# A change to a kernel

A Trainium2 kernel in raw Bass. Each change is traced through the code before it is run; then its result is given, and at the end why.

## The inputs

From the reference program:

~~~python
D_MODEL = 1024
BATCH = 1
SEQ = 256
DEPTH = 1
GRID_W = 64
MEM_LEN = 256
HG_HEADS = 8
HG_DIM = 128
HG_WIDTH = HG_HEADS * HG_DIM
HG_CHUNK = 64
NA_HEADS = 8
NA_DIM = 64
NA_WIDTH = NA_HEADS * NA_DIM
NA_KH = 8
NA_KW = 16
CA_HEADS = 4
CA_DIM = 128
CA_WIDTH = CA_HEADS * CA_DIM
N_BRANCH = 3
D_FF = 2816
CONV_W = 3
EPS = 1e-6
F_FLOOR = 1e-12
MASK_NEG = -1e30
IN_SIZES = (HG_WIDTH,) * 5 + (NA_WIDTH,) * 3 + (CA_WIDTH,) + (D_MODEL,) * N_BRANCH
IN_COLS = sum(IN_SIZES)
DEPTH_2 = 2
N_MIXERS = 2
N_RWKV_LAYERS = (DEPTH_2 + 1) // 2
N_GMLP_LAYERS = DEPTH_2 // 2
N_MEM = 256
RWKV_HEAD = 64
RWKV_HEADS = D_MODEL // RWKV_HEAD
LORA_DECAY = 64
LORA_AAA = 64
LORA_GATE = 160
GN_EPS = 64e-5
GMLP_CHUNK = 128
GMLP_WIDTH = 2 * D_MODEL
GMLP_GROUP_DIM = 128
GMLP_GROUPS = GMLP_WIDTH // GMLP_GROUP_DIM
XATTN_HEADS = 4
XATTN_HEAD_DIM = D_MODEL // XATTN_HEADS
RMS_EPS = 1e-6
_drawn_inputs = setup_inputs
def setup_inputs(seed=0):
    out = dict(first_inputs(seed))
    for name, value in second_inputs(seed + 1).items():
        if name != "x":
            out[name + "_2"] = value
    return out
def setup_inputs(seed=0):
    import zlib
    import numpy as np
    out = dict(_drawn_inputs(seed))
    spreads = {}
    factors = {'norm_mix': 3.487,
     'hg_gnorm': 4.847,
     'na_rpb': 3.557,
     'mem_norm': 8.0,
     'conv_b': 5.129,
     'mem_norm_2': 6.436,
     'xattn_norm_2': 8.0,
     'rwkv_w1_2': 4.467,
     'rwkv_w2_2': 4.595,
     'rwkv_k_k_2': 3.447,
     'rwkv_ln_b_2': 8.0,
     'gmlp_v_norm_2': 6.969,
     'ffn2_norm_2': 3.661,
     'gmlp_b_s_2': 2.883}
    for name, (base, spread) in spreads.items():
        noise = np.random.default_rng([zlib.crc32(name.encode()), seed]).standard_normal(out[name].shape)
        drawn = base * np.exp(spread * noise) if base else spread * noise
        out[name] = __import__('jax').numpy.asarray(drawn.astype(out[name].dtype))
    for name, factor in factors.items():
        out[name] = (out[name] * factor).astype(out[name].dtype)
    return out
~~~

## The kernel

This version passes the check below. Parts that the changes do not touch are left out, as marked.

~~~python
from contextlib import ExitStack
import numpy as np
import concourse.bass as bass
from concourse import mybir
F32 = mybir.dt.float32
F32R = mybir.dt.float32r
I32 = mybir.dt.int32
ALU = mybir.AluOpType
ACT = mybir.ActivationFunctionType
AX = mybir.AxisListType.X
P = 128
D = 1024
KT = D // P
T = 256
TB = T // P
# ... lines 16 to 20 left out
NA_H, NA_D, NA_COLS, NA_WIN = 8, 64, 64, 16
# ... lines 22 to 32 left out
BANKS = 4
# ... lines 34 to 59 left out
C_RESET = 128 * len(CONSTS) + 64 * len(FOLDED)
C_WINDOW = C_RESET + T
N_CONST = C_WINDOW + NA_COLS
# ... lines 63 to 71 stand in the diff
MIX_BEHIND = (0, 1), (2,), (3, 4), (5, 6), (7,)
SEG, BLK = {}, {}
_seg = _blk = 0
for _name, _banks, _blocks in SEGMENTS:
    SEG[_name], BLK[_name] = _seg, _blk
# ... lines 77 to 79 left out
OPERAND = {n: i for i, n in enumerate(
    ["mem", "mix0", "hg", "merged", "ffn0", "ffn1", "mem2", "rw_k", "rw_w", "rw_a", "rw_g", "rw_r", "lora", "rw_v",
     "rw_o", "x0", "ffn2", "ffn3", "mix2", "gm0", "gm1", "x1", "ffn4"])}
MIXED = {"rw_k": 2, "rw_w": 1, "rw_a": 4, "rw_g": 5, "rw_r": 0, "rw_v": 3}
NORM = {n: i for i, n in enumerate(
    ["mem", "mix0", "ffn0", "mem2", "ffn1", "mix1", "x0", "ffn2", "ffn3", "mix2", "x1", "ffn4", "fin2"])}
LATE = ("mem", "ffn0", "ffn1", "x0", "ffn2", "ffn3", "mix2", "x1", "ffn4")
PLAIN = {n: i for i, n in enumerate(n for n in NORM if n not in LATE)}
# ... lines 88 to 98 stand in the diff
""".split()
class Bag:
    pass
class Half:
    def __init__(self, whole, part):
        self.whole, self.part = whole, part
    def __getitem__(self, at):
        rows, cols = at
        first, last = cols.start or 0, FP if cols.stop is None else cols.stop
        k = first // T
        if k == (last - 1) // T:
            c = (2 * k + self.part) * T + first % T
            return self.whole[rows, c:c + last - first]
        assert first % T == last % T == 0
        pairs = self.whole[rows, 2 * first:2 * last].rearrange("p (k a t) -> p k a t", a=2, t=T)
# ... lines 114 to 132 left out
        def both(name, pages=1):
# ... lines 134 to 149 left out
        t.pages, t.page_r = both("pages", N_PAGES)
        t.page = [t.pages[:, i * FP:(i + 1) * FP] for i in range(N_PAGES)]
# ... lines 152 to 159 left out
        t.ps = ctx.enter_context(nc.psum_tensor("ps", [P, 8, 512], F32))
# ... lines 161 to 185 left out
def tiles(ap, n=KT):
    return ap.rearrange("p (n t) -> p n t", n=n)
def load_program(sp, a, t, s):
    def load(n, slot, first=False):
# ... lines 190 to 200 left out
    load(1, 1, first=True)
    sp.dma_start(t.x[:], a.x_t).then_inc(s["x_in"], 16)
    sp.dma_start(t.const[:, P:N_CONST], a.consts[:, P:N_CONST]).then_inc(s["consts_in"], 16)
    def bias(n):
        row, h = n // NA_H, n % NA_H
        part = slice(NA_COLS * (1 - row % 2), NA_COLS * (2 - row % 2))
        dst = t.page[14 + row // 2][part, :].rearrange("p (h r c) -> p h r c", h=NA_H, r=4)
        sp.dma_start(dst[:, h], a.bias_window(h, row)).then_inc(s["bias_rest" if row // 2 else "bias_in"], 16)
# ... lines 209 to 219 left out
    for q in range(4):
        c = slice(q * 512, (q + 1) * 512)
        sp.wait_ge(s["norm_out"], KT * (len(PLAIN) - 1) + 2 * q + 2)
        sp.dma_start(a.out[:, c], t.h[:, c]).then_inc(s["out_done"], 16)
def tensor_program(pe, t, s):
    ps = t.ps
# ... lines 226 to 230 left out
    def idle_products(bank, count, fresh=True):
# ... lines 232 to 237 left out
    def bank_free(n):
        if not isinstance(n, int) or n >= BANKS:
            pe.wait_ge(s["u_evac"], n - (BANKS - 1))
    def up_piece(n, bank, b, hf, act, name=None, at_=None):
# ... lines 242 to 252 left out
        mm.then_inc(s["piece_done"], 1)
    def token_piece(n, bank, b, hf, act, name=None):
# ... lines 255 to 264 left out
        mm.then_inc(s["piece_done"], 1)
    def token_pair_piece(n, b, p, act):
# ... lines 267 to 275 left out
        mm.then_inc(s["piece_done"], 1)
# ... lines 277 to 279 left out
    def up_block(n, bank, b, act, name=None, between=lambda: None):
# ... lines 281 to 284 left out
    def wide_block(n, bank, b, name=None, between=lambda: None):
        bank_free(n + 1)
        for hf in range(2):
            if hf:
                between()
            wh, wl = piece(b, hf)
            for run in ((0, 1), (2, 3)) if name and hf else (range(4),):
                for part in range(2):
                    for kk in run:
                        k = 4 * hf + kk
                        if part == 0:
                            operand_part(name, k)
                        for j in range(2):
                            cols = slice(kk * 256 + j * P, kk * 256 + (j + 1) * P)
                            if part == 0:
                                mm = pe.matmul(ps[:, bank + j, :], wh[:, cols], t.norm_r[:, 2 * k * T:2 * (k + 1) * T],
                                               start=k == 0, stop=False, skip_group_check=True)
                            else:
# ... lines 303 to 308 stand in the diff
    def half_project(seg, act, first, count=2):
        for n in range(first, first + count):
            bank_free(SEG[seg] + n)
# ... lines 312 to 317 left out
            mm.then_inc(s["piece_done"], 1)
    def project(seg, act, first=0, n=4, groups=1, token=False, name=None):
        n0, b0 = SEG[seg] + first, BLK[seg] + first
        body = token_block if token else up_block
        if groups > 1:
            with pe.Fori(0, groups) as i:
                for k in range(n):
                    body(i * n + (n0 + k), (n0 + k) % BANKS, At(i * n + (b0 + k), b0 + k), act)
            return
        for k in range(n):
            body(n0 + k, (n0 + k) % BANKS, b0 + k, act, None if k else name)
# ... lines 329 to 334 left out
        parts, bank = norm_partial(t, name), 6 if name == "mem2" else 4
# ... lines 336 to 344 left out
    norm_parts = (t.sq_r, t.h_r)
    def ffn(f, seg, name):
        n, b = SEG[seg], BLK[seg]
        def down(step, blk, buf):
            pe.wait_ge(s["hidden_ready"], step + (f * FIT + 1))
            hid = hidden_parts(t, buf)
            for k in range(2):
# ... lines 352 to 355 left out
                mm.then_inc(s["piece_done"], 1)
# ... lines 357 to 363 left out
        pe.wait_ge(s["norm_var"], NORM[name] + 1)
        pe.wait_ge(s["zero_row"], 1)
        for bank in range(4, 8):
# ... lines 367 to 380 left out
        pe.wait_ge(s["hidden_ready"], (f + 1) * FIT)
# ... lines 382 to 389 left out
        pe.sem_inc(s["piece_done"], 2)
    def swiglu(f, seg, name):
# ... lines 392 to 415 left out
        pe.wait_ge(s["norm_var"], NORM[name] + 1)
        for p in range(HT):
            w = piece(b + 2 * FIT + p // 2, p % 2)
            if p == 0:
                pe.wait_ge(s["hidden_ready"], f * FIT + FIT - 2)
            if p == 4:
                pe.wait_ge(s["hidden_ready"], (f + 1) * FIT)
            quarter = 4 * p // HT
            if 4 * p % HT == 0 and quarter >= 2:
                pe.wait_ge(s["x_up"], 4 * f + quarter - 1)
            cut = (4 * p + 3) // HT * HT
            if 4 * p < cut:
                down_part(w, range(4 * p, cut))
                if cut // HT >= 2:
                    pe.wait_ge(s["x_up"], 4 * f + cut // HT - 1)
# ... lines 431 to 436 left out
            mm.then_inc(s["piece_done"], 1)
    def attention(head, between, ahead):
        def scores(heads):
            made = [(g, head(g)) for g in heads]
            for g, a in made:
                if a.ready:
                    pe.wait_ge(s["u_evac"], a.ready)
# ... lines 444 to 459 left out
        def mix(heads):
            made = [(g, head(g)) for g in heads]
            for g, a in made:
                if a.mix_ready:
                    pe.wait_ge(s["u_evac"], a.mix_ready)
# ... lines 465 to 531 left out
        at_ = WOVEN + k // 2
# ... lines 533 to 574 left out
        at_ = step_block(i)
# ... lines 576 to 646 left out
    pe.sem_inc(s["piece_done"], 1)
# ... lines 648 to 672 left out
    def turn_tokens(q):
# ... lines 674 to 680 left out
        for c in range(4):
            made = ps[:, 4 + q % 2, c * P:(c + 1) * P]
# ... lines 683 to 709 left out
    def joint_matrices(g, left):
        bank = 4 * (g % 2) + 2
        for u, par, tok, e in chunk_units(g):
            made = ps[rows[par], bank + e, :].rearrange("p (k n) -> p k n", k=2)[:, :, u * CH:(u + 1) * CH]
# ... lines 714 to 746 left out
    def invert_z(g):
        bank, y, inv = 4 * (g % 2) + 2, rw_product(t, g), rw_inverse(t, g)
        for u in range(4):
            for first in range(2):
                for turned in range(2):
                    for par, e in ((0, first), (1, 1 - first)):
                        across = rows[1 - par]
                        at_, x = (4 * e + u) * CH, e * 512 + 256 + u * CH
                        made, kept = y[across, at_:at_ + CH], inv[across, x:x + CH]
# ... lines 756 to 760 left out
        bank, y, inv = 4 * (g % 2) + 2, rw_product(t, g), rw_inverse(t, g)
# ... lines 762 to 783 left out
    def next_level(g0, before, lv, second=invert_z, fill=lambda: None):
# ... lines 785 to 790 left out
        for g in (g0, g0 + 1):
            pe.wait_ge(s["rw_zt_sb"], inv_at(g, before) + 1)
            pe.wait_ge(s["rw_y_sb"], inv_at(g, lv) + 1)
            pe.sem_inc(s["rw_pass"], 1)
# ... lines 795 to 822 left out
        at_ = b * D + scan_col(c, e)
        return slice(at_, at_ + CH)
    def rhs_at(n_, c):
        at_ = n_ * P + c % 4 // 2 * CH
# ... lines 827 to 883 left out
        at_ = c % 2 * T + n_ * CH
# ... lines 885 to 906 left out
    pe.wait_ge(s["rw_t_sb"], 12)
# ... lines 908 to 943 left out
    pe.wait_ge(s["rw_std"], 1)
    idle_products(4, 30)
    project("rw_o", (t.page_r[10], t.page_r[7]), name="rw_o")
# ... lines 947 to 953 stand in the diff
                    mm = pe.matmul(ps[:, memory_bank(i, "score", h), qb * 256:(qb + 1) * 256], t.page[0][:, cols + qb * P:cols + (qb + 1) * P],
                                   t.page[14][:, cols:cols + T], start=c == 0, stop=c == 1)
            mm.then_inc(s["att_scores"], 1)
# ... lines 957 to 965 left out
        def mix(h):
# ... lines 967 to 971 left out
                    at_ = mb * D + h * XA_D + c * P
                    mm = pe.matmul(ps[:, memory_bank(i, "out", h), c * T:(c + 1) * T], t.page[15][:, at_:at_ + P],
                                   memory_turned(t, h)[:, mb * T:(mb + 1) * T], start=mb == 0, stop=mb == TB - 1)
# ... lines 975 to 987 stand in the diff
        scores(3)
        for h in range(1, XA_H):
            turn(h)
            mix(h - 1)
        mix(XA_H - 1)
        for k in range(4):
            n = SEG[f"xo{i}"] + k
            bank_free(n)
            for hf in range(2):
# ... lines 997 to 1004 left out
                                      [t.page_r[q][:, c * T:(c + 1) * T] for q in (2, 1)],
                                      start=c == 0 and j == 0, stop=c == KT - 1)
                mm.then_inc(s["piece_done"], 1)
# ... lines 1008 to 1014 stand in the diff
                  start=b == 0, stop=True, skip_group_check=True)
    norm_sum("mix2")
    for first in range(0, 8, 2):
        token_pair("gm_v", norm_parts, first)
# ... lines 1019 to 1021 left out
    def mix_pair(q):
# ... lines 1023 to 1026 left out
            pe.wait_ge(s["gm_mixed"], q - 3)
        for j in range(4):
            g, b = 2 * q + j // 2, j % 2
            mm = pe.matmul(ps[:, 4 + q % 4, j * P:(j + 1) * P],
# ... lines 1031 to 1041 stand in the diff
        bank_free(n)
        for k4 in range(4):
            w = piece(b + k4 // 2, k4 % 2)
            for j in range(2):
# ... lines 1046 to 1053 left out
            mm.then_inc(s["piece_done"], 1)
    memory_attention(1, "x1")
    swiglu(4, "ffn4", "ffn4")
# ... lines 1057 to 1065 left out
        self.number, self.first = number, first
# ... lines 1067 to 1079 left out
    page = HIDDEN_PAGES[min(f, 2)][k // 4]
    return t.page_r[page][:, k % 4 * 2 * T:(k % 4 + 1) * 2 * T]
def hidden_pair(t, f, st):
    page = HIDDEN_PAGES[min(f, 2)][st // 2]
# ... lines 1084 to 1094 left out
def norm_partial(t, name):
    return t.page[7][:, 0:2 * T] if name in ("mem", "mem2") else t.work[:, 2 * T:4 * T]
def final_partial(t, q):
# ... lines 1098 to 1103 stand in the diff
    return t.page[7][:, 2 * T:3 * T]
HG_STEPS = [(level, hh) for level in ("same", 64, *LEVELS, 128) for hh in range(2)]
BLOCK_STEPS = (0, 1, 2, 4, 5, 7, 8, 10, 12, 13, 15)
# ... lines 1107 to 1115 left out
def split_pair(t, first, second, m):
    base = t.pages[:, first:first + m]
    return bass.AP(tensor=base.tensor, offset=base.offset,
                   ap=[list(base.ap[0]), [2 * m, 512 // m], [second - first + m, 2], [1, m]])
def strided_pair(t, first, second):
    base = t.pages[:, first:first + 1]
# ... lines 1122 to 1193 left out
    x, h, seg = t.x[:, :], t.h[:, :], SEG
    low = Half(t.norm[:, :], 1)
# ... lines 1196 to 1216 left out
def scalar_program(act, a, t, s):
    ps = t.ps
# ... lines 1219 to 1221 left out
    def high(b, halves=(0, 1)):
        b0 = block0(b) + AHEAD
        if isinstance(b, int) and b0 >= N_BLK:
            return
        b = b + AHEAD
        act.wait_ge(s["raw_in"][b0 % 2], (b0 // 2 + 1) * 16 if isinstance(b, int) else b * 8 + (16 - b0 % 2 * 8))
        for hf in halves:
            if not isinstance(b, int) or b0 >= 2:
                act.wait_ge(s["piece_done"], b * 2 + (hf - 3))
            f(t.wh[(2 * b0 + hf) % PIECE_SLOTS][:], t.raw[b0 % 2][:, hf * 1024:(hf + 1) * 1024],
              ACT.Copy).then_inc(s["high_done"], 1)
    def highs(seg, first=0, n=4):
        for k in range(n):
            high(BLK[seg] + first + k)
    def operand_high(name, src, dst, ready, width=512):
        for q in range(4):
            c = slice(q * width, (q + 1) * width)
            ready(q)
            f(dst[:, c], src[:, c], ACT.Copy).then_inc(s["op_high"], 1)
    def operand_quarter(name, src, dst, q, ready=None):
        c = slice(q * 512, (q + 1) * 512)
        act.wait_ge(s[ready or name], q + 1)
        f(dst[:, c], src[:, c], ACT.Copy).then_inc(s["op_high"], 1)
    def norm_squares(name, dst, halves=(0, 1)):
        i = NORM[name]
        src, (sem, first, step), _, _ = norms[name]
        if i:
            act.wait_ge(s["norm_part"], 2 * i)
        for hf in halves:
            act.wait_ge(sem, first + step * hf)
            c = slice(hf * 1024, (hf + 1) * 1024)
            f(dst[:, c], src[:, c], ACT.Square).then_inc(s["norm_sq"], 1)
    def log_root(dst, src, scale, col, var_read):
        f(dst, src, ACT.Ln, scale=scale, bias=t.stat[:, col:col + 1]).then_inc(s[var_read], 1)
    def norm_root(name):
# ... lines 1257 to 1259 left out
        act.wait_ge(s["norm_var"], NORM[name] + 1)
        f(t.rstd[:], t.rstd[:], ACT.Exp, scale=-0.5).then_inc(s["norm_std"], 1)
        if name in OPERAND and name not in LATE:
            operand_high(name, norms[name][3], NORM_HIGH(t, name),
                         lambda q: act.wait_ge(s["norm_out"], KT * PLAIN[name] + 2 * (q + 1)))
    def joint_root(name):
# ... lines 1266 to 1274 left out
        act.wait_ge(s["norm_var"], NORM["mem2"] + 1)
        f(mem2_rstd(t), mem2_rstd(t), ACT.Exp, scale=-0.5).then_inc(s["norm_std"], 1)
        act.wait_ge(s["norm_var"], NORM[name] + 1)
        f(log2, var, ACT.Ln, scale=1.0 / D, bias=eps).then_inc(s["fin_log2"], 1)
        act.wait_ge(s["fin_logs"], 1)
        f(t.rstd[:], log2, ACT.Exp, scale=-0.5).then_inc(s["norm_std"], 1)
# ... lines 1281 to 1285 left out
    def late_quarter(name, q):
        src, (sem, first, step), gain, _ = norms[name]
        act.wait_ge(sem, first + step // 2 * (q - 1))
        for k in (2 * q, 2 * q + 1):
            c = slice(k * T, (k + 1) * T)
            ins = f(t.sq_r[:, c], src[:, c], ACT.Copy, scale=par(t, gain[0], gain[1] + k))
# ... lines 1292 to 1310 left out
    def take(n, bank, b, dst, func=ACT.Copy):
        act.wait_ge(s["piece_done"], b * 2 + 2)
        src = ps[:, bank, :]
# ... lines 1314 to 1319 stand in the diff
            f(page[:, tb * D + col:tb * D + col + 512], ps[:, (n + tb) % BANKS, :], ACT.Copy).then_inc(s["u_evac"], 1)
    def take_run(seg, page, first=0, n=4, func=ACT.Copy):
        for k in range(n):
# ... lines 1323 to 1325 left out
    def take_groups(seg, page0, first, groups, func=ACT.Copy):
        n0, b0 = SEG[seg] + first, BLK[seg] + first
        with act.Fori(0, groups) as i:
            for k in range(4):
                b = At(i * 4 + (b0 + k), b0 + k)
                high(b)
                take(None, (n0 + k) % BANKS, b,
                     t.pages[:, bass.ds(i * FP + (page0 * FP + k * 512), 512)], func)
    def take_tokens(seg, region, width, first=0, n=4, func=ACT.Copy):
        for k in range(n):
            high(BLK[seg] + first + k)
            dst = region.rearrange("p (b c) -> p b c", b=TB)[:, :, k * 256:(k + 1) * 256]
            take(SEG[seg] + first + k, (SEG[seg] + first + k) % BANKS, BLK[seg] + first + k, dst, func)
    def attention(scale, dst, between, ahead):
# ... lines 1340 to 1350 left out
        def turned(g):
# ... lines 1352 to 1354 left out
            to, made = (x.rearrange("p (n q) -> p n q", q=P) for x in (att_turned(t, g), ps[:, 6, :]))
            f(to, made[:, :, ::-1] if g < NA_H else made, ACT.Copy).then_inc(s["att_turned_sb"], 1)
        def out_high(g, heads):
            act.wait_ge(s["att_out"], g + heads)
            f(dst(g)[0], ps[:, 7, 0:T], ACT.Copy).then_inc(s["att_high"], heads)
# ... lines 1360 to 1379 left out
    for q in range(4):
# ... lines 1381 to 1386 left out
        if q == 1:
            act.wait_ge(s["first_in"], 16)
            f(t.wh[0][:], t.raw[0][:, 0:1024], ACT.Copy).then_inc(s["high_done"], 1)
# ... lines 1390 to 1400 left out
    act.wait_ge(s["norm_var"], 1)
    f(mem2_rstd(t), mem2_rstd(t), ACT.Exp, scale=-0.5).then_inc(s["norm_std"], 1)
# ... lines 1403 to 1408 left out
    for k in range(2):
# ... lines 1410 to 1412 left out
        act.wait_ge(s["piece_done"], 2 * (BLK["mem_v"] + k) + 2)
        act.wait_ge(s["u_evac"], n)
# ... lines 1415 to 1418 left out
        ins.then_inc(s["u_evac"], 1)
    def take_sigmoids(at_):
# ... lines 1421 to 1423 left out
        act.wait_ge(s["piece_done"], b * 2 + 2)
        f(t.page[11 + d][:, c], ps[:, n % BANKS, :], ACT.Sigmoid)
        f(t.page[2 + d][:, c], ps[:, n % BANKS, :], ACT.Sigmoid, scale=-1.0).then_inc(s["u_evac"], 1)
    def log(dst, src):
        act.preload_act_table_set("natural_log_exp_and_others")
        f(dst, src, ACT.Ln).then_inc(s["hg_log"], 1)
    for at_ in range(8):
# ... lines 1431 to 1436 left out
    for at_ in (12, 13):
# ... lines 1438 to 1446 left out
        page, k = (t.page[4], t.page[8], t.page[9], t.page[2])[at_ // 4 - 6], at_ % 4
# ... lines 1448 to 1472 left out
    def take_scores(i):
# ... lines 1474 to 1488 left out
        else:
            for par, rows in enumerate(halves):
                dst = t.page[14][rows, hh * 1024:(hh + 1) * 1024].rearrange("p (n c) -> p n c", c=P)
# ... lines 1492 to 1515 left out
        at_ = step_block(i)
# ... lines 1517 to 1563 left out
    def ffn(fi, seg, prev=None):
# ... lines 1565 to 1577 left out
        def two_steps(i, first=False):
# ... lines 1579 to 1611 left out
        two_steps(0, first=True)
# ... lines 1613 to 1616 left out
    def conv_crossed(st, k, half, first=False):
# ... lines 1618 to 1621 left out
        f(tiles(conv_in(t, k, half), 2), ps[:, 2 * half:2 * half + 2, T:2 * T], ACT.Copy).then_inc(s["conv_cross"], 1)
# ... lines 1623 to 1639 left out
    def swiglu(fi, seg, prev=None, first=3, then=None):
# ... lines 1641 to 1678 left out
    def blocks(seg, page, first, n=1):
        take_run(seg, page[:, first * 512:], first, n)
    def memory_values(first, n=2):
# ... lines 1682 to 1697 left out
    act.wait_ge(s["piece_done"], 2 * BLK["lora"] + 3)
# ... lines 1699 to 1706 left out
    def take_read(k):
        n = SEG["rw_r"] + k
        act.wait_ge(s["piece_done"], 2 * (BLK["rw_r"] + 1 + k) + (1 if k == 0 else 2))
        f(t.page[7][:, k * 512:(k + 1) * 512], ps[:, n % BANKS, :], ACT.Copy).then_inc(s["u_evac"], 1)
# ... lines 1711 to 1727 left out
    act.wait_ge(s["rw_cum"], 1)
    act.preload_act_table_set("natural_log_exp_and_others")
    f(t.page[3], t.page[3], ACT.Exp, scale=-RATE).then_inc(s["rw_exp"], 1)
    f(t.page[11], t.page[2], ACT.Exp, scale=RATE).then_inc(s["rw_exp"], 1)
    f(t.page[2], t.page[2], ACT.Exp, scale=-RATE).then_inc(s["rw_exp"], 1)
    highs("rw_r", 3, 1)
    take_read(2)
    for q in range(4):
        c = slice(q * 512, (q + 1) * 512)
        act.wait_ge(s["rw_kkfloor"], q + 1)
        f(t.page[13][:, c], t.page[13][:, c], ACT.Ln).then_inc(s["rw_kkln"], 1)
    for q in range(4):
        c = slice(q * 512, (q + 1) * 512)
        act.wait_ge(s["rw_kkln"], q + 1)
        f(t.page[13][:, c], t.page[13][:, c], ACT.Exp, scale=-0.5).then_inc(s["rw_kkvar"], 1)
# ... lines 1743 to 1745 left out
    act.wait_ge(s["piece_done"], 2 * BLK["lora2"] + 2)
    act.wait_ge(s["rw_kkn"], 1)
    f(t.page[13][:, 0:1024].rearrange("p (a b) -> p a b", a=2), ps[:, 4:6, :], ACT.Copy)
    f(t.page[13][:, 1024:].rearrange("p (a b) -> p a b", a=2), ps[:, 6:8, :], ACT.Copy).then_inc(s["lora_out"], 1)
    mixed_high("rw_v")
    memory_values(1, 1)
    for q in range(4):
        c = slice(q * 512, (q + 1) * 512)
        act.wait_ge(s["rw_bonus_sum"], q + 1)
        f(t.page[0][:, c], ps[:, 4 + q, :], ACT.Copy).then_inc(s["rw_bonus_sb"], 1)
    highs("mem2_v", 1, 2)
    take_pair(SEG["mem2_v"] + 1, BLK["mem2_v"] + 1, t.page[15], 512)
    def take_turned(first, n):
        for q in range(first, first + n):
            dst = (t.page[5], t.page[6], t.page[1])[q // 4]
            b, half = q % 4 // 2, q % 2
            act.wait_ge(s["rw_t"], q + 1)
            f(dst[:, b * D + half * 512:b * D + (half + 1) * 512], ps[:, 4 + q % 2, :], ACT.Copy).then_inc(s["rw_t_sb"], 1)
# ... lines 1764 to 1768 left out
    def plain(made, g, bank, col, page):
        act.wait_ge(s[made], g + 1)
        f(group(page, g).rearrange("p (e n) -> p e n", e=2), ps[:, bank:bank + 2, col:col + 256],
          ACT.Copy).then_inc(s["rw_plain"], 1)
# ... lines 1773 to 1777 left out
    def take_product(g, lv):
        act.wait_ge(s["rw_y"], inv_at(g, lv) + 1)
        f(rw_product(t, g), ps[:, g % 2, :], ACT.Copy).then_inc(s["rw_y_sb"], 1)
# ... lines 1781 to 1784 left out
    def take_last(g0):
        for g in (g0, g0 + 1):
            bank = 4 * (g % 2) + 2
            act.wait_ge(s["rw_z"], inv_at(g, len(LEVELS) - 2) + 1)
            f(rw_inverse(t, g).rearrange("p (e k c n) -> p k c e n", e=2, k=2, c=2)[:, 1],
              ps[:, bank:bank + 2, 0:256].rearrange("p c (e n) -> p c e n", e=2), ACT.Copy).then_inc(s["rw_zt_sb"], 1)
# ... lines 1791 to 1815 left out
    for n_ in range(NCH):
# ... lines 1817 to 1821 left out
        f(rw_rhs(t)[:, 256:512].rearrange("p (e n) -> p e n", e=2), ps[:, 2:4, n_ * P:(n_ + 1) * P],
          ACT.Copy, scale=-1.0).then_inc(s["rw_rhs_sb1"], 1)
        act.wait_ge(s["rw_u1"], n_ + 1)
        f(used_pairs(t, po, b, 1), made_pairs(t, po, 1), ACT.Copy).then_inc(s["rw_u_sb1"], 1)
# ... lines 1826 to 1829 left out
    for q in range(4):
# ... lines 1831 to 1835 left out
        if q:
            operand_quarter("rw_o", t.page[7], t.page_r[10], q - 1, "rw_out")
    operand_quarter("rw_o", t.page[7], t.page_r[10], 3, "rw_out")
    act.dma_start(t.page[5], a.bias_rows).then_inc(s["rows_in"], 16)
    act.dma_start(t.page[9], a.mix_weights).then_inc(s["rows_in"], 16)
    highs("rw_o", n=3)
    def memory_heads(i):
# ... lines 1843 to 1850 left out
        def turned(h):
            act.wait_ge(s["att_turned"], g0 + h + 1)
            f(memory_turned(t, h), ps[:, memory_bank(i, "turned", h), :], ACT.Copy).then_inc(s["att_turned_sb"], 1)
        def out(h):
            act.wait_ge(s["att_out"], g0 + h + 1)
# ... lines 1856 to 1861 stand in the diff
        turned(1)
        exp(3)
        out(0)
        turned(2)
        out(1)
# ... lines 1867 to 1884 stand in the diff
    norm_root("mix2")
    act.wait_ge(s["gm_root"], 1)
# ... lines 1887 to 1893 stand in the diff
    act.wait_ge(s["gm_root"], 2)
    for k in range(4):
        highs("gm_v", 2 * k, 2)
        n, c = SEG["gm_v"] + 2 * k, slice(k * 512, (k + 1) * 512)
        act.wait_ge(s["piece_done"], 2 * (BLK["gm_v"] + 2 * k) + 4)
        for b in range(TB):
            f(t.page[2 + b][:, c], ps[:, (n + b) % BANKS, :], ACT.Gelu_apprx_tanh,
              scale=t.stat[:, 44 + b:45 + b]).then_inc(s["u_evac"], 1)
        act.wait_ge(s["u_evac"], n + 2)
# ... lines 1903 to 1910 left out
    for q in range(4):
        c = slice(q * 512, (q + 1) * 512)
        f(t.page[3][:, c], t.page[3][:, c], ACT.Copy, scale=t.stat[:, 35:36]).then_inc(s["gm_vout1"], 1)
    def gated_high(q):
        page, c = q // 4, slice(q % 4 * 512, (q % 4 + 1) * 512)
# ... lines 1916 to 1925 stand in the diff
    memory_attention(1, BLK["gm_o"] + 7)
    def final_square(q):
        c = slice(q * 512, (q + 1) * 512)
        act.wait_ge(s["x_up"], 4 * 4 + q + 1)
# ... lines 1930 to 1932 left out
    def weighted(k):
        c = slice(k * T, (k + 1) * T)
        f(t.h[:, c], t.x[:, c], ACT.Copy, scale=par(t, "final_norm_2", k)).then_inc(s["fin_weight"], 1)
    swiglu(4, "ffn4", BLK["xo1"] + 3, 0, final_square)
# ... lines 1937 to 1943 left out
    log_root(t.rstd[:], ps[:, 4, 0:T], 1.0 / D, COL_EPS, "norm_var")
    act.wait_ge(s["norm_var"], NORM["fin2"] + 1)
    f(t.rstd[:], t.rstd[:], ACT.Exp, scale=-0.5).then_inc(s["norm_std"], 1)
    act.wait_ge(s["out_done"], 4 * 16)
def vector_program(dve, t, s):
    ps = t.ps
    norms = norm_table(t, s)
    link = Link(dve, s["dve_chain"])
    ts, tt, stt = dve.tensor_scalar, dve.tensor_tensor, dve.scalar_tensor_tensor
    def low(b, halves=(0, 1)):
        b0 = block0(b) + AHEAD
        if isinstance(b, int) and b0 >= N_BLK:
            return
        b = b + AHEAD
        for hf in halves:
            i = (2 * b0 + hf) % PIECE_SLOTS
            dve.wait_ge(s["high_done"], b * 2 + (hf + 1))
            tt(t.wl[i][:], t.raw[b0 % 2][:, hf * 1024:(hf + 1) * 1024], t.wh[i][:].bitcast(F32),
               ALU.subtract).then_inc(s["low_done"], 1)
    def lows(seg, first=0, n=4):
        for k in range(n):
            low(BLK[seg] + first + k)
# ... lines 1966 to 1969 left out
    def operand_low(name, src, high, dst, width=512):
        for q in range(4):
            c = slice(q * width, (q + 1) * width)
            dve.wait_ge(s["op_high"], 4 * OPERAND[name] + q + 1)
            tt(dst[:, c], src[:, c], high[:, c].bitcast(F32), ALU.subtract).then_inc(s["op_low"], 1)
    def operand_quarter(name, src, high, dst, q):
        c = slice(q * 512, (q + 1) * 512)
        dve.wait_ge(s["op_high"], 4 * OPERAND[name] + q + 1)
        tt(dst[:, c], src[:, c], high[:, c].bitcast(F32), ALU.subtract).then_inc(s["op_low"], 1)
    def norm_parts(name, squares, halves=(0, 1)):
        parts = norm_partial(t, name)
        def made(ins, hf):
# ... lines 1982 to 1985 left out
            tt(parts[:, 0:T], parts[:, 0:T], parts[:, T:2 * T], ALU.add).then_inc(s["norm_part"], 1)
        for hf in halves:
# ... lines 1988 to 1995 left out
            made(tt(parts[:, hf * T:(hf + 1) * T], squares[:, at_:at_ + T], squares[:, at_ + T:at_ + 2 * T], ALU.add), hf)
    def norm_scale(name, rstd=None):
        src, _, gain, dst = norms[name]
        dve.wait_ge(s["norm_std"], NORM[name] + 1)
        for k in range(KT):
            c = slice(k * T, (k + 1) * T)
            stt(dst[:, c], src[:, c], par(t, gain[0], gain[1] + k), t.rstd[:] if rstd is None else rstd,
                ALU.mult, ALU.mult).then_inc(s["norm_out"], 1)
        if name in OPERAND and rstd is None:
            operand_low(name, dst, NORM_HIGH(t, name), NORM_LOW(t, name))
    def norm(name, prev=None):
        norm_parts(name, t.sq)
# ... lines 2008 to 2010 left out
    def late_quarters(name, quarters, sums=True):
# ... lines 2012 to 2014 left out
        for q in quarters:
# ... lines 2016 to 2021 left out
            if q == 1 and sums:
                norm_parts(name, t.page[12], (0,))
    def late_norm(name, prev=None):
        late_quarters(name, range(4) if prev is None else (3,))
        if prev is not None:
            low(prev)
        norm_parts(name, t.page[12], (1,))
# ... lines 2029 to 2034 stand in the diff
            if k < 3 or not then:
                low(BLK[seg] + k)
            else:
                late_quarters(then, (0, 1))
            dve.wait_ge(s["piece_done"], 2 * (BLK[seg] + k) + 2)
            c = slice(k * 512, (k + 1) * 512)
            tt(t.x[:, c], ps[:, n_ % BANKS, :], t.x[:, c], ALU.add).then_inc(s["u_evac"], 1)
            if then and k == 3:
                late_quarters(then, (2,))
    def attention(scale, dst, piece, behind):
        def pre(g):
# ... lines 2046 to 2049 left out
            if g < NA_H:
# ... lines 2051 to 2054 left out
                made, drawn = blocks(att_buf(t, g)), 1.0
                bias = t.pages[:, 14 * FP:16 * FP].rearrange("p (b m) -> p b m", b=TB)[:, :, g * 256:(g + 1) * 256]
                link(stt(made, src, scale(g), bias, ALU.mult, ALU.add))
                src = made
# ... lines 2059 to 2126 left out
    dve.wait_ge(s["norm_std"], 1)
    for k in range(2):
        dve.wait_ge(s["piece_done"], 2 * (BLK["mem_k"] + k) + 2)
        tt(t.page[10][:, k * 512:(k + 1) * 512].rearrange("p (n t) -> p n t", n=2),
           ps[:, (SEG["mem_k"] + k) % BANKS, :].rearrange("p (n t) -> p n t", n=2),
           mem2_rstd(t).unsqueeze(1).broadcast_to([P, 2, T]), ALU.mult).then_inc(s["u_evac"], 1)
# ... lines 2133 to 2139 left out
    def forget(d):
        dve.wait_ge(s["u_evac"], SEG["w_in"] + 4 * (d + 1))
# ... lines 2142 to 2162 left out
    def running_keys(d):
        dve.wait_ge(s["hg_log"], 2 * d + 2)
        dst = t.page[(7, 3)[d]]
        tt(dst, t.page[11 + d], dst, ALU.subtract).then_inc(s["hg_ready"], 1)
    def masked_bias(page, ready):
# ... lines 2168 to 2170 left out
        tt(table, table, outside, ALU.add).then_inc(s["bias_ready"], 1)
# ... lines 2172 to 2184 left out
    tt(t.page[2], t.page[2], t.page[3], ALU.add).then_inc(s["hg_ksum"], 1)
# ... lines 2186 to 2246 left out
    def gated(m):
        seg, gate = (("na_o", 8), ("ca_o", 9))[m // 2]
        dve.wait_ge(s["att_gates"], m // 2 + 1)
        for k in (m % 2 * 2, m % 2 * 2 + 1):
# ... lines 2251 to 2253 left out
            dst = t.page[10] if seg == "na_o" else t.work
# ... lines 2255 to 2282 left out
        at_ = step_block(i - 1)
# ... lines 2284 to 2344 left out
    def ffn(fi, seg, links, prev=None):
# ... lines 2346 to 2407 left out
        dve.sem_inc(s["u_evac"], 2)
    def conv_scale(k, half):
        u = conv_in(t, k, half)
        scaled(u, tiles(u, 2), 2).then_inc(s["conv_u"], 1)
# ... lines 2412 to 2448 left out
    def swiglu(fi, seg, prev=None, then=None, after=lambda q: None):
# ... lines 2450 to 2452 left out
        def whole(out, bank, done):
            dve.wait_ge(s["crossed"], done)
            wide = tiles(out, 2)
            link(tt(wide, ps[:, bank:bank + 2, 0:T], wide, ALU.add))
            dve.sem_inc(s["u_evac"], 2)
        for st in range(FIT):
            k, done = st % 2, 2 * ((fi - 1) * FIT + st)
            gate = t.work[:, 1024 + k * 512:1536 + k * 512]
            made = t.page[13][:, k * 512:(k + 1) * 512]
# ... lines 2462 to 2469 left out
            scaled(gate, tiles(gate, 2), 2).then_inc(s["gate_scaled"], 1)
# ... lines 2471 to 2480 left out
            tt(low_, tiles(plain, 2), high_.bitcast(F32), ALU.subtract).then_inc(s["hidden_ready"], 1)
        d = b + 2 * FIT
        def x_quarter(q):
            dve.wait_ge(s["piece_done"], 2 * d + quarter_pieces(q))
            c = slice(q * 512, (q + 1) * 512)
            made, x = ps[:, down_bank(q):down_bank(q) + 2, :], tiles(t.x[:, c], 2)
# ... lines 2487 to 2591 left out
    for q in range(4):
        c = slice(q * 512, (q + 1) * 512)
        dve.wait_ge(s["rw_kkvar"], q + 1)
        ins = tt(t.page[4][:, c], t.page[4][:, c], t.page[13][:, c], ALU.mult)
    ins.then_inc(s["rw_kkn"], 1)
    lows("rw_r", 4, 1)
    dve.wait_ge(s["rw_kkn"], 1)
    dve.wait_ge(s["rw_exp"], 3)
    tt(t.page[3], t.page[3], t.page[4], ALU.mult)
    lows("lora2", n=1)
    dve.wait_ge(s["u_evac"], SEG["rw_r"] + 4)
    dve.wait_ge(s["piece_done"], 2 * BLK["lora2"] + 2)
    for k in range(KT):
        c = slice(k * T, (k + 1) * T)
        ins = stt(t.work[:, c], t.page[7][:, c], par(t, "rwkv_r_k_2", k), t.page[8][:, c], ALU.mult, ALU.mult)
        if k % 2:
            ins.then_inc(s["rw_bonus_in"], 1)
# ... lines 2609 to 2616 left out
    tt(t.page[7], t.page[7], t.page[2], ALU.mult).then_inc(s["rw_dec"], 1)
# ... lines 2618 to 2621 left out
    def made(bank, j):
# ... lines 2623 to 2627 left out
    def first_inverse(g):
        dve.wait_ge(s["rw_lx"], g + 1)
        tt(view(rw_lower(t, g)), made(4 * (g % 2) + 2, 0), mask("strict"), ALU.mult).then_inc(s["rw_lt"], 1)
        plain, turned = (inverse_parts(g)[:, :, k] for k in range(2))
        dve.wait_ge(s["rw_ab"], g + 1)
        tt(plain, made(0, 0), mask("lower1"), ALU.mult).then_inc(s["rw_lx_read"], 1)
        tt(turned, made(0, 1), mask("upper1"), ALU.mult).then_inc(s["rw_lx_read"], 1)
        dve.wait_ge(s["rw_lx_read"], 2 * g + 1)
        tt(plain, mask("diag"), plain, ALU.subtract).then_inc(s["rw_xx"], 1)
    def first_turned(g):
        turned = inverse_parts(g)[:, :, 1]
        dve.wait_ge(s["rw_lx_read"], 2 * g + 2)
        tt(turned, mask("diag"), turned, ALU.subtract).then_inc(s["rw_xt"], 1)
    for g0 in range(0, KT // 2, 2):
# ... lines 2642 to 2660 left out
        if g0 == 0:
            dve.wait_ge(s["rw_bonus_sb"], 4)
            dve.wait_ge(s["u_evac"], SEG["rw_v"] + 4)
# ... lines 2664 to 2697 left out
    def normed(q):
# ... lines 2699 to 2701 left out
        tt(t.page[7][:, c], t.page[8][:, c], t.page[0][:, c], ALU.add).then_inc(s["rw_out"], 1)
# ... lines 2703 to 2707 left out
    residual("rw_o", then="x0")
    def memory_heads(i, query):
# ... lines 2710 to 2729 left out
        query(3)
# ... lines 2731 to 2736 left out
        low_out(0)
        probs(3)
        for h in range(1, XA_H):
# ... lines 2740 to 2771 stand in the diff
       ALU.mult).then_inc(s["gm_mask"], 1)
    low_groups("gm_v", 0, 2)
    dve.wait_ge(s["gm_vnorm"], 4)
    link(dve.tensor_reduce(t.stat[:, 32:34], t.stat[:, 16:24].rearrange("p (k b) -> p b k", b=TB), AX, ALU.add))
    link(ts(t.stat[:, 34:36], t.stat[:, 32:34], 1.0 / GM_W, EPS, ALU.mult, ALU.add))
# ... lines 2777 to 2782 left out
        page = q // 4
        operand_quarter(f"gm{page}", t.page[7 + page], t.page_r[10 + page], t.page_r[7 + page], q % 4)
    def mixed_quarter(q):
        dve.wait_ge(s["gm_mix"], q + 1)
        tmp = t.work[:, (q % 2) * 512:(q % 2 + 1) * 512]
        for g in (2 * q, 2 * q + 1):
# ... lines 2789 to 2791 left out
            ins = stt(both_(tmp[:, c]), both_(ps[:, 4 + q % 4, c]), par(t, "gmlp_v_norm_2", g), bias, ALU.mult, ALU.add)
        link(ins)
        dve.wait_ge(s["gm_up"], q + 1)
        tt(t.pages[:, 7 * FP + q * 512:7 * FP + (q + 1) * 512], tmp, t.pages[:, q * 512:(q + 1) * 512],
# ... lines 2796 to 2798 left out
    gate_half(2)
    lows("gm_w", 0, 1)
    for k, behind in enumerate(MIX_BEHIND):
        gate_half(3 + k)
        lows("gm_w", 1 + k, 1)
# ... lines 2804 to 2806 left out
    for q in range(4):
# ... lines 2808 to 2811 left out
        dve.wait_ge(s["piece_done"], 2 * (BLK["gm_o"] + 2 * q) + 4)
        tt(t.x[:, c], ps[:, (SEG["gm_o"] + q) % BANKS, :], t.x[:, c], ALU.add).then_inc(s["u_evac"], 1)
# ... lines 2814 to 2816 left out
    dve.wait_ge(s["norm_std"], NORM["fin2"] + 1)
    for q in range(4):
        out = tiles(t.h[:, q * 512:(q + 1) * 512], 2)
        dve.wait_ge(s["fin_weight"], 2 * q + 2)
        tt(out, out, t.rstd[:, :].unsqueeze(1).broadcast_to([P, 2, T]), ALU.mult).then_inc(s["norm_out"], 2)
def pool_program(pool, t, s):
# ... lines 2823 to 2843 left out
    for g0 in pairs:
        for lv in range(len(LEVELS) - 1):
            for g in (g0, g0 + 1):
                if lv == 0:
                    pool.wait_ge(s["rw_lt"], g + 1)
# ... lines 2849 to 2908 left out
def weight_stream(i):
# ... lines 2910 to 2919 left out
    gm_o = k_blocks(i["gmlp_w_o_2"][0][:D]), k_blocks(i["gmlp_w_o_2"][0][D:])
# ... lines 2921 to 2976 left out
~~~

## The check

Each version is built for the chip and then run in the instruction-level simulator with its race detector on. The run must end, and the outputs must be finite and agree with the reference within bounds. A version can fail by a data race, a semaphore race, a deadlock, NaN or inf, wrong values, a read of memory that it has not written, or a refusal by the build. The simulator fills memory that was never written with NaN and refuses most reads of bytes that still belong to an earlier tile. The race detector takes semaphore waits and drains, with what follows from them, as order. Queue order serves between TensorE's matmuls and transposes, except in the row-tile case below; on another engine it does not order a compute instruction's write after an earlier compute instruction's read, whatever the distance. It also counts as data races, when nothing orders them, two engines on one PSUM bank and 32-partition quadrant, reads included; two matmuls from different row tiles of one tiling mode into one bank and quadrant; and two Pool instructions in which different Q7 cores both read or both write the same 16 partitions, the cores being counted from each operand's start partition. A wait on an engine's compute instruction covers its earlier compute instructions. Most reads of SBUF or PSUM bytes last written under another tensor's name are refused, padding included.

## Change 1, to the kernel above

~~~diff
--- before.py
+++ after.py
@@ -63,9 +63,9 @@
 SEGMENTS = [
     ("mem_k", 2, 2), ("mem_v", 2, 2), ("w_in", 40, 40), ("na_o", 4, 2), ("ca_o", 4, 2), ("hg_o", 4, 4),
     ("w_out", 4, 4), ("ffn0", 44, 33), ("ffn1", 44, 33), ("mem2_k", 4, 4), ("rw_k", 4, 4), ("mem2_u", 1, 1), ("lora", 0, 1),
-    ("rw_r", 4, 5), ("lora2", 0, 1), ("mem2_v", 3, 3), ("rw_v", 4, 4), ("rw_o", 4, 4), ("xq0", 4, 4), ("xo0", 4, 4),
-    ("ffn2", 44, 33), ("ffn3", 44, 33), ("gm_u", 2, 2), ("gm_v", 8, 8), ("gm_w", 6, 6), ("gm_o", 4, 8),
-    ("xq1", 4, 4), ("xo1", 4, 4), ("ffn4", 44, 33),
+    ("rw_r", 4, 5), ("lora2", 0, 1), ("mem2_v", 3, 3), ("rw_v", 4, 4), ("rw_o", 4, 4), ("xq0", 8, 4), ("xo0", 4, 4),
+    ("ffn2", 44, 33), ("ffn3", 44, 33), ("gm_u", 4, 2), ("gm_v", 8, 8), ("gm_w", 12, 6), ("gm_o", 4, 8),
+    ("xq1", 8, 4), ("xo1", 4, 4), ("ffn4", 44, 33),
 ]
 W_IN_ORDER = [*range(8, 16), *range(0, 4), *range(20, 28), *range(4, 8), *range(16, 20), *range(32, 40), *range(28, 32)]
 WOVEN = 18
@@ -88,11 +88,11 @@
 SEM_NAMES = """
 consts_in ones_in params_in first_in x_in mem_in mem_rest mem_root mem2_in bias_in bias_rest rows_in out_done piece_done high_done low_done op_high op_low u_evac
 att_low zero_row inner_zero hidden_made hidden_high crossed att_high att_gates norm_sq norm_part acc_done norm_sum
-norm_var norm_std norm_out x_up gate_ready gate_scaled hidden_ready conv_cross conv_u conv_mid gelu_ready dve_chain
+norm_var norm_std norm_out x_up gate_ready gate_scaled hidden_ready conv_cross conv_u conv_mid gelu_ready proj_cross proj_in dve_chain
 att_scores att_max att_exp att_prob att_turned att_turned_sb att_out lb_zero lb_exp bias_ready conv_done
 hg_silu hg_floor hg_keys hg_ksum hg_ready hg_log rw_kk lora_mm gm_vvar hg_expo hg_exp hg_gh hg_sc hg_taken hg_kept hg_joined hg_av
 hg_o hg_sq hg_var hg_varsb hg_std hg_out merged lora_mid lora_out rw_mix rw_kk2 rw_kksum rw_kkfloor
-rw_kkln rw_kkvar rw_kkn rw_bonus_in rw_bonus_sum rw_bonus_sb rw_cum rw_exp rw_dec rw_t rw_t_sb rw_lx rw_mb rw_rk rw_lt rw_lx_read rw_xx
+rw_kkln rw_kkvar rw_kkn rw_bonus_in rw_bonus_sum rw_bonus_sb rw_cum rw_exp rw_dec rw_t rw_t_sb rw_lx rw_lt rw_lx_read rw_xx
 rw_plain rw_masked rw_lm rw_phase rw_pass rw_xt rw_y rw_y_sb rw_z rw_z_sb rw_zt_sb rw_rhs0 rw_rhs1 rw_rhs_sb0 rw_rhs_sb1 rw_u0 rw_u1 rw_u_sb0 rw_u_sb1 rw_centre
 rw_ab rw_kp rw_ds0 rw_ds1 rw_s0 rw_s1 rw_turn rw_yt rw_sq rw_var rw_varsb
 rw_std rw_out fin_gain fin_half fin_x fin_sq fin_weight fin_log fin_inv fin_log2 fin_logs fin_std gm_vnorm gm_vstd gm_vout0 gm_vout1 gm_mask gm_mix gm_mixed gm_root gm_up
@@ -303,6 +303,10 @@
                                 mm = pe.matmul(ps[:, bank + j, T:2 * T], wl[:, cols], t.sq_r[:, k * T:(k + 1) * T],
                                                start=False, stop=k == KT - 1, skip_group_check=True)
             mm.then_inc(s["piece_done"], 1)
+    def wide_project(seg, first=0, n=4, name=None):
+        for k in range(first, first + n):
+            at_ = SEG[seg] + 2 * k
+            wide_block(at_, at_ % BANKS, BLK[seg] + k, None if k else name)
     def token_block(n, bank, b, act, name=None):
         for hf in range(2):
             token_piece(n, bank, b, hf, act, name)
@@ -947,7 +951,7 @@
     def memory_heads(i):
         g0 = NA_H + CA_H + XA_H * i
         def scores(h):
-            pe.wait_ge(s["u_evac"], SEG[f"xq{i}"] + h + 1)
+            pe.wait_ge(s["proj_in"], proj_at(f"xq{i}", h) + 1)
             for qb in range(TB):
                 for c in range(2):
                     cols = (2 * h + c) * T
@@ -975,13 +979,12 @@
             mm.then_inc(s["att_out"], 1)
         return scores, turn, mix
     def memory_attention(i, name):
-        project(f"xq{i}", norm_parts, n=1, name=name)
-        project(f"xq{i}", norm_parts, first=1, n=1)
+        wide_project(f"xq{i}", n=2, name=name)
         norm_sum(name)
-        project(f"xq{i}", norm_parts, first=2, n=1)
+        wide_project(f"xq{i}", 2, 1)
         scores, turn, mix = memory_heads(i)
         scores(0)
-        project(f"xq{i}", norm_parts, first=3, n=1)
+        wide_project(f"xq{i}", 3, 1)
         scores(1)
         scores(2)
         turn(0)
@@ -1008,7 +1011,7 @@
     memory_attention(0, "x0")
     swiglu(2, "ffn2", "ffn2")
     swiglu(3, "ffn3", "ffn3")
-    project("gm_u", norm_parts, n=2, name="mix2")
+    wide_project("gm_u", n=2, name="mix2")
     pe.wait_ge(s["norm_part"], 2 * NORM["mix2"] + 2)
     for b in range(TB):
         pe.matmul(ps[:, 5, b:b + 1], norm_partial(t, "mix2")[:, b * P:(b + 1) * P], cst(t, "ones")[:, 0:1],
@@ -1031,11 +1034,11 @@
                            t.page[2 + b][:, g * P:(g + 1) * P], t.page[4][:, g * P:(g + 1) * P],
                            start=True, stop=True)
         mm.then_inc(s["gm_mix"], 1)
-    project("gm_w", norm_parts, n=2)
+    wide_project("gm_w", n=2)
     pe.wait_ge(s["gm_mask"], 1)
     mix_quarters(MIX_BEHIND[0])
     for k in range(2, 6):
-        project("gm_w", norm_parts, first=k, n=1)
+        wide_project("gm_w", k, 1)
         mix_quarters(MIX_BEHIND[k - 1])
     for q in range(4):
         n, b = SEG["gm_o"] + q, BLK["gm_o"] + 2 * q
@@ -1098,6 +1101,13 @@
     return t.work[:, 1024 + q * T:1024 + (q + 1) * T]
 def conv_in(t, k, half):
     return t.page[13][:, k * 1024 + half * 512:k * 1024 + (half + 1) * 512]
+def proj_at(seg, k):
+    order = [("xq0", 4), ("gm_u", 2), ("gm_w", 6), ("xq1", 4)]
+    at_ = 0
+    for name, n in order:
+        if name == seg:
+            return at_ + k
+        at_ += n
 def first_spare(t, hf):
     return t.page[7][:, 1024 + hf * 512:1536 + hf * 512]
 def mem2_rstd(t):
@@ -1314,6 +1324,10 @@
         if len(dst.shape) == 3:
             src = src.rearrange("p (b c) -> p b c", b=dst.shape[1])
         f(dst, src, func).then_inc(s["u_evac"], 1)
+    def proj_crossed(seg, k, dst):
+        bank = (SEG[seg] + 2 * k) % BANKS
+        act.wait_ge(s["piece_done"], 2 * (BLK[seg] + k) + 2)
+        f(tiles(dst, 2), ps[:, bank:bank + 2, T:2 * T], ACT.Copy).then_inc(s["proj_cross"], 1)
     def take_pair(n, b, page, col):
         act.wait_ge(s["piece_done"], 2 * b + 4)
         for tb in range(TB):
@@ -1856,6 +1870,7 @@
             f(memory_out(t, h)[0], ps[:, memory_bank(i, "out", h), :], ACT.Copy).then_inc(s["att_high"], 1)
         exp(0)
         highs(f"xq{i}", 3, 1)
+        query_crossed(i, 3)
         exp(1)
         turned(0)
         exp(2)
@@ -1867,18 +1882,29 @@
         turned(3)
         out(2)
         out(3)
+    def query_crossed(i, k):
+        proj_crossed(f"xq{i}", k, t.page[0][:, k * 512:(k + 1) * 512])
     def memory_attention(i, prev=None):
         late_norm(f"x{i}", prev)
-        highs(f"xq{i}", n=2)
+        highs(f"xq{i}", n=1)
+        query_crossed(i, 0)
+        highs(f"xq{i}", 1, 1)
+        query_crossed(i, 1)
         norm_root(f"x{i}")
         highs(f"xq{i}", 2, 1)
+        query_crossed(i, 2)
         memory_heads(i)
         highs(f"xo{i}", n=3)
     memory_attention(0, BLK["rw_o"] + 3)
     swiglu(2, "ffn2", BLK["xo0"] + 3, 0, lambda q: late_quarter("ffn3", q))
     swiglu(3, "ffn3", last_down(2), 3, lambda q: late_quarter("mix2", q))
     late_norm("mix2", last_down(3), (3,))
-    highs("gm_u", n=2)
+    def half_crossed(k):
+        seg, n = ("gm_u", k) if k < 2 else ("gm_w", k - 2)
+        proj_crossed(seg, n, t.pages[:, k * 512:(k + 1) * 512])
+    for k in range(2):
+        highs("gm_u", k, 1)
+        half_crossed(k)
     act.preload_act_table_set("natural_log_exp_and_others")
     act.wait_ge(s["norm_sum"], NORM["mix2"] + 1)
     f(t.stat[:, 44:46], ps[:, 5, 0:TB], ACT.Ln, scale=1.0 / D, bias=t.stat[:, COL_EPS:COL_EPS + 1]).then_inc(s["gm_root"], 1)
@@ -1887,7 +1913,7 @@
     f(t.stat[:, 44:46], t.stat[:, 44:46], ACT.Exp, scale=-0.5).then_inc(s["gm_root"], 1)
     def gate_gelu(k):
         c = slice(k * 512, (k + 1) * 512)
-        act.wait_ge(s["u_evac"], (SEG["gm_u"] + k if k < 2 else SEG["gm_w"] + k - 2) + 1)
+        act.wait_ge(s["proj_in"], proj_at("gm_u", k) + 1)
         f(t.pages[:, c], t.pages[:, c], ACT.Gelu_apprx_tanh).then_inc(s["gm_up"], 1)
     gate_gelu(0)
     gate_gelu(1)
@@ -1916,10 +1942,14 @@
         act.wait_ge(s["gm_mixed"], q + 1)
         f(t.page_r[10 + page][:, c], t.page[7 + page][:, c], ACT.Copy).then_inc(s["op_high"], 1)
     high(BLK["gm_w"])
-    gate_gelu(2)
+    half_crossed(2)
     for k, behind in enumerate(MIX_BEHIND):
-        high(BLK["gm_w"] + 1 + k)
-        gate_gelu(3 + k)
+        high(BLK["gm_w"] + 1 + k, (0,))
+        gate_gelu(2 + k)
+        high(BLK["gm_w"] + 1 + k, (1,))
+        half_crossed(3 + k)
+        if k == len(MIX_BEHIND) - 1:
+            gate_gelu(3 + k)
         for q in behind:
             gated_high(q)
     highs("gm_o", n=7)
@@ -2029,6 +2059,11 @@
     def scaled(out, in_, n):
         return tt(out.rearrange("p (n t) -> p n t", n=n), in_,
                   t.rstd[:, :].unsqueeze(1).broadcast_to([P, n, T]), ALU.mult)
+    def proj_whole(seg, k, dst):
+        bank = (SEG[seg] + 2 * k) % BANKS
+        dve.wait_ge(s["proj_cross"], proj_at(seg, k) + 1)
+        link(tt(tiles(dst, 2), ps[:, bank:bank + 2, 0:T], tiles(dst, 2), ALU.add))
+        dve.sem_inc(s["u_evac"], 2)
     def residual(seg, first=0, n=4, then=None):
         for k in range(first, first + n):
             n_ = SEG[seg] + k
@@ -2740,32 +2775,42 @@
             low_out(h)
     def memory_attention(i, then, prev=None):
         late_norm(f"x{i}", prev)
-        lows(f"xq{i}", n=2)
+        def whole(k):
+            low(BLK[f"xq{i}"] + k)
+            proj_whole(f"xq{i}", k, t.page[0][:, k * 512:(k + 1) * 512])
+        def spread(k):
+            made = t.page[0][:, k * 512:(k + 1) * 512]
+            scaled(made, tiles(made, 2), 2).then_inc(s["proj_in"], 1)
+        def query(k):
+            whole(k)
+            spread(k)
+        whole(0)
+        whole(1)
         dve.wait_ge(s["norm_std"], NORM[f"x{i}"] + 1)
-        def query(k):
-            if k > 1:
-                low(BLK[f"xq{i}"] + k)
-            dve.wait_ge(s["piece_done"], 2 * (BLK[f"xq{i}"] + k) + 2)
-            scaled(t.page[0][:, k * 512:(k + 1) * 512],
-                   ps[:, (SEG[f"xq{i}"] + k) % BANKS, :].rearrange("p (n t) -> p n t", n=2),
-                   2).then_inc(s["u_evac"], 1)
-        for k in range(3):
-            query(k)
+        spread(0)
+        spread(1)
+        query(2)
         memory_heads(i, query)
         residual(f"xo{i}", then=then)
     memory_attention(0, "ffn2", BLK["rw_o"] + 3)
     swiglu(2, "ffn2", BLK["xo0"] + 3, "ffn3")
     swiglu(3, "ffn3", last_down(2), "mix2")
     late_norm("mix2", last_down(3))
-    lows("gm_u", n=2)
+    def gate_whole(k):
+        seg, n = ("gm_u", k) if k < 2 else ("gm_w", k - 2)
+        proj_whole(seg, n, t.pages[:, k * 512:(k + 1) * 512])
+    def gate_scale(k):
+        made = t.pages[:, k * 512:(k + 1) * 512]
+        scaled(made, tiles(made, 2), 2).then_inc(s["proj_in"], 1)
+    def gate_half(k):
+        gate_whole(k)
+        gate_scale(k)
+    for k in range(2):
+        lows("gm_u", k, 1)
+        gate_whole(k)
     dve.wait_ge(s["norm_std"], NORM["mix2"] + 1)
-    def gate_half(k):
-        n, b = (SEG["gm_u"] + k, BLK["gm_u"] + k) if k < 2 else (SEG["gm_w"] + k - 2, BLK["gm_w"] + k - 2)
-        dve.wait_ge(s["piece_done"], 2 * b + 2)
-        scaled(t.pages[:, k * 512:(k + 1) * 512],
-               ps[:, n % BANKS, :].rearrange("p (n t) -> p n t", n=2), 2).then_inc(s["u_evac"], 1)
-    gate_half(0)
-    gate_half(1)
+    gate_scale(0)
+    gate_scale(1)
     dve.wait_ge(s["rows_in"], 32)
     cols = lambda ap: ap.rearrange("p (g c) -> p g c", g=GM_G)
     tt(cols(t.page[4]), cols(t.page[9]), cst(t, "causal").unsqueeze(1).broadcast_to([P, GM_G, P]),
~~~

### Trace

1. The hunks in order.
 - SEGMENTS: xq0 and xq1 go from 4 to 8 banks, gm_u from 2 to 4, gm_w from 6 to 12. Block counts stay.
 - SEM_NAMES: adds `proj_cross proj_in`, drops `rw_mb rw_rk`.
 - TensorE: `wide_project` is added; `scores` waits `proj_in`; xq, gm_u and gm_w use wide blocks on two banks.
 - `proj_at` is added as a count table.
 - ScalarE: `proj_crossed` copies columns T:2T of two banks into page[0] or `t.pages`; `query_crossed` and `half_crossed` call it; `gate_gelu` waits `proj_in`; the gm_w loop is re-ordered.
 - VectorE: `proj_whole` adds columns 0:T and adds 2 to `u_evac`; `spread` and `gate_scale` scale in place and increment `proj_in`.

2. Segment starts. Summing the printed table gives xq0 = 172, xo0 = 180, ffn2 = 184, ffn3 = 228, gm_u = 272, gm_v = 276, gm_w = 284, gm_o = 296, xq1 = 300, xo1 = 308, ffn4 = 312. Every wide start is a multiple of 4, so `at_ % BANKS` is 0 or 2, and `bank + 1` stays within 0..3.

3. Does a wide block overwrite a bank still being read? `bank_free(n + 1)` waits `u_evac >= n - 2`. For gm_u block 1, n = 274, so the count is 272, the end of ffn3. For xq0 block 2, n = 176, so the count is 174, reached by `dve.sem_inc(s["u_evac"], 2)` after `whole(0)`. ScalarE reads the bank first and VectorE waits `proj_cross` before reading it, so the two engines are never together on one bank. The Trainium skill's PSUM page counts two readers as a collision; that wait answers it.

4. Is `u_evac` met by mixed increments? VectorE's gm_u increments precede `proj_in`, which ScalarE awaits in gate_gelu(0) and gate_gelu(1) before its gm_v takes. ScalarE's gm_v takes precede `half_crossed(2)`, whose `proj_cross` VectorE awaits before its gm_w increments. Both handovers are ordered.

5. Counts in `proj_at`: xq0 has 0..3, gm_u 4..5, gm_w 6..11, xq1 12..15. `gate_gelu(k)` waits 4 + k + 1, up to 12 at k = 7. VectorE's scale order 0, 1, 2, ... matches, as does the copy order on ScalarE.

6. Page[0] as a ScalarE target. In memory attention 0 the earlier reader is `normed`, which increments `rw_out`; ScalarE has waited for `rw_out` through the rw_o quarters. In memory attention 1 the readers are the mixing products, and ScalarE has waited for `gm_mixed` 8 in `gated_high(7)`. In-place scaling follows a linked add. The removed names `rw_mb` and `rw_rk` have no printed use. VectorE's writers of `t.norm_r` for x0, mix2 and x1 are in left-out lines, so whether the wide operand holds those norms cannot be read here.

7. Memory attention as a cycle: TensorE block 0, ScalarE crossed(0), VectorE whole(0), block 1, crossed(1), whole(1), then norm_root and spread. Block 2 needs count 174 and finds it. `scores(0)` needs `proj_in` 1. Block 3 needs SEG + 4 and finds it after whole(1). `query_crossed(i, 3)` sits after `exp(0)` and needs only block 3, which TensorE issues right after scores(0). No cycle appears there.

8. The gm_w loop on ScalarE. Before the loop, gelu(0) and gelu(1) are done, so `gm_up` is 2. The old code ran `gate_gelu(2)` ahead of the loop and `gate_gelu(3 + k)` inside it. The new one runs `half_crossed(2)` ahead and `gate_gelu(2 + k)` inside, with `gate_gelu(3 + k)` only at the last k. Does each trip's `gated_high` still find its gelu? MIX_BEHIND is `(0, 1), (2,), (3, 4), (5, 6), (7,)`, unchanged.
 - k = 0: gelu(2), `gm_up` = 3. Quarters 0 and 1 need 1 and 2. Met.
 - k = 1: gelu(3), `gm_up` = 4. Quarter 2 needs 3. Met.
 - k = 2: gelu(4), `gm_up` = 5. Quarters 3 and 4 need 4 and 5. Met with nothing to spare.
 - k = 3: gelu(5), `gm_up` = 6. Quarters 5 and 6 need 6 and 7. Quarter 6 is short by one.
 - k = 4: gelu(6) and gelu(7) come only here.

9. Following quarter 6. On VectorE, `mixed_quarter(6)` runs `dve.wait_ge(s["gm_up"], q + 1)`, that is 7, before the product of `tmp` with `t.pages[:, q * 512:...]`. On ScalarE at k = 3, `gated_high(6)` runs `act.wait_ge(s["gm_mixed"], q + 1)`, also 7. The seventh `gm_up` increment is gelu(6), later on ScalarE's own queue than that wait. The line that increments `gm_mixed` is left out; the names and the consumer's q + 1 put it on the mixing product, after the `gm_up` wait.

10. Can anything else release it? `gate_gelu` is the only printed place that increments `gm_up`, and its calls are now 0, 1, 2 + k and the final 7. The old loop had called gelu(6) at k = 3, so the same table was met exactly. TensorE cannot help: its remaining gm_w block and mixing need ScalarE's `high` and VectorE's drains. ScalarE waits on VectorE's seventh product, and VectorE waits on ScalarE's seventh gelu.

11. Weighing. The left-out norm writers leave values open, but those would show only after a finished run. The loop at k = 3 is a certain circular wait on every schedule: `gated_high(6)` against `mixed_quarter(6)`. The forecast is a deadlock in the gm_w loop.

Verdict before the run: it deadlocks (chance of passing: 4 in 100).

### Result

The version deadlocked.

~~~text
DeadlockException: Deadlock detected!
simulate(): machine quiescent with 9 timeline(s) still parked — deadlock:
  Core 0: DVE waits for ACT, ACT waits for DVE.
  The program has branches, so an instruction said to be still to come may never run.
  Core 0: DVE is stuck at I-20016 (TensorTensor, kernel.py:2840): gm_up (Sem252) is 6 and must be >= 7. ACT I-16371 (Activation, kernel.py:1917) would add 1, but comes 3 instructions after I-16366, where ACT is stuck; 1 more instruction would add to it.
  Core 0: ACT is stuck at I-16366 (Activation, kernel.py:1943): gm_mixed (Sem250) is 6 and must be >= 7. DVE I-20016 (TensorTensor, kernel.py:2840) would add 1, but DVE is stuck at it; 1 more instruction would add to it.
  Core 0: PL is stuck at I-20642 (EventSemaphore, just after kernel.py:2887): barrier_Pool_Activation_PE_DVE_SP_gather (Sem96) is 0 and must be >= 4. SP I-20639 (Drain, just after kernel.py:223) would add 1, but comes 12 instructions after I-20645, where SP is stuck; 3 more instructions would add to it.
  Core 0: SP is stuck at I-20645 (FusedRegOps, just before kernel.py:193): low_done (Sem115) is 480 and must be >= 482. DVE I-20025 (TensorTensor, kernel.py:1991) would add 1, but comes 5 instructions after I-20016, where DVE is stuck; 95 more instructions would add to it.
  Core 0: PE i
~~~

## Trying a fix

Steps 8 to 10 found it: ACT holds `gm_mixed` at 6 of 7 in `gated_high(6)`, DVE holds `gm_up` at 6 of 7. Quarter 6 must move to the trip containing `gate_gelu(6)`; editing the shared `MIX_BEHIND` table keeps all three engines in step.

~~~diff
--- before.py
+++ after.py
@@ -70,5 +70,5 @@
 W_IN_ORDER = [*range(8, 16), *range(0, 4), *range(20, 28), *range(4, 8), *range(16, 20), *range(32, 40), *range(28, 32)]
 WOVEN = 18
-MIX_BEHIND = (0, 1), (2,), (3, 4), (5, 6), (7,)
+MIX_BEHIND = (0, 1), (2,), (3, 4), (5,), (6, 7)
 SEG, BLK = {}, {}
 _seg = _blk = 0
~~~

At k = 3 `gm_up` is 6 and quarter 5 needs 6; at k = 4 it is 8 before quarters 6 and 7, which need 7 and 8. There are still five entries, and TensorE's bank wait for quarter 7 is `gm_mixed` 4, already met. The left-out VectorE lines likely just walk `behind`. The main risk is a race or wrong value in the wide operands or the second memory attention, which the deadlock hid. Chance of passing: 80 in 100.

The patched version passed the check.

The run confirms that the cycle is gone and the outputs agree; the patched version was not run on a chip. The patch cures the fault. It gives up mixing quarter 6 on TensorE ahead of the last gm_w block. "Quarter 6 must move" is too strong: `gate_gelu(6)` could instead run before the quarters at k = 3. The forecast guessed at the left-out VectorE lines.

## Why change 1 failed

An in-order queue cannot pass a wait whose release depends on its own later instruction. The rule comes from the code and the message. Before the change, `gate_gelu(3 + k)` ran ahead of the quarters, so each trip but the last had one gelu more in hand. A chip would hang too: the Trainium skill's page on debugging hangs lists unsatisfiable semaphore waits as a cause.

The trace in hindsight. The forecast was right, and steps 8 and 9 decided it. Step 10's reason about TensorE is loose. The message's `low_done` of 480 is 240 blocks, one past the last gm_w block, so that block's weights were already split. TensorE cannot help because neither `gm_up` nor `gm_mixed` is its to add to. Step 9 had to infer, the line being left out, that the mixing product increments `gm_mixed`; the message confirms it, since I-20016 "would add 1". Step 6 left open who fills `t.norm_r` for the wide operand. The patched version keeps the wide blocks and agrees with the reference, which closes that doubt in the simulator.

To carry over. When a producer call in a loop shared by engines is moved later, tabulate its semaphore at each point where the producer's own queue waits for the consumer, against the highest count that the consumer needs by then, especially where the trips take unequal groups such as `(0, 1), (2,), (3, 4), (5, 6), (7,)`.
